# A change to a kernel

A Trainium2 kernel in raw Bass. Each change is traced through the code before it is run; then its result is given, and at the end why.

## The inputs

From the reference program:

~~~python
D_MODEL = 1024
BATCH = 1
SEQ = 256
DEPTH = 2
N_A_LAYERS = DEPTH // 2
N_B_LAYERS = DEPTH - N_A_LAYERS
D_SSM = D_MODEL
SSM_GROUP = 16
N_GROUPS = D_SSM // SSM_GROUP
STATE = 64
N_HEADS = 16
HEAD_DIM = 64
D_ATT = N_HEADS * HEAD_DIM
D_FF = 2816
CONV_W = 3
Q_BLOCK = 128
EPS = 1e-6
DT_MIN = 1e-3
DT_MAX = 1e-1
N_HEADS_A = 16
N_KV_A = 4
HEAD_DIM_A = 64
WINDOW = 128
N_HEADS_B = 8
KEY_DIM_B = 128
VAL_DIM_B = 128
CONV_K = 4
CHUNK = 64
NUM_BUCKETS = 32
MAX_DISTANCE = 128
DN_ALPHA = (2 * DEPTH) ** 0.25
DN_BETA = (8 * DEPTH) ** -0.25
LN_EPS = 1e-5
NORM_EPS = 1e-6
NEG_INF = -1e30
Q_A = N_HEADS_A * HEAD_DIM_A
KV_W = N_KV_A * HEAD_DIM_A
QK_B = N_HEADS_B * KEY_DIM_B
V_B = N_HEADS_B * VAL_DIM_B
CONV_CH = 2 * QK_B + V_B
SPLIT_SIZES = (Q_A, KV_W, KV_W, CONV_CH, N_HEADS_B, N_HEADS_B, V_B, 2 * D_MODEL)
N_IN = sum(SPLIT_SIZES)
SPLIT_POINTS = tuple(int(s) for s in np.cumsum(SPLIT_SIZES)[:-1])
_drawn_inputs = setup_inputs
def setup_inputs(seed=0):
    out = dict(first_inputs(seed))
    for name, value in second_inputs(seed + 1).items():
        if name != "x":
            out[name + "_2"] = value
    return out
def setup_inputs(seed=0):
    import zlib
    import numpy as np
    out = dict(_drawn_inputs(seed))
    spreads = {}
    factors = {'norm_mix': 5.139,
     'norm_ffn': 2.668,
     'norm_kv': 5.112,
     'norm_final': 2.723,
     'ssm_a_re': 8.0,
     'ssm_b_re': 3.231,
     'ssm_b_im': 3.204,
     'ssm_c_re': 3.255,
     'ssm_c_im': 3.207,
     'ffn_conv_b': 7.917,
     'dn_norm_g_2': 6.942,
     'sinks_2': 8.0,
     'rel_bias_2': 3.131}
    for name, (base, spread) in spreads.items():
        noise = np.random.default_rng([zlib.crc32(name.encode()), seed]).standard_normal(out[name].shape)
        drawn = base * np.exp(spread * noise) if base else spread * noise
        out[name] = __import__('jax').numpy.asarray(drawn.astype(out[name].dtype))
    for name, factor in factors.items():
        out[name] = (out[name] * factor).astype(out[name].dtype)
    return out
~~~

## The kernel

This version passes the check below. Parts that the changes do not touch are left out, as marked.

~~~python
import math
from contextlib import ExitStack
import numpy as np
import concourse.bass as bass
from concourse import mybir
F32 = mybir.dt.float32
F32R = mybir.dt.float32r
ALU = mybir.AluOpType
ACT = mybir.ActivationFunctionType
AX_X = mybir.AxisListType.X
P = 128
SEQ = 256
D = 1024
KT = D // P
# ... lines 15 to 23 left out
GROUPS, GH, ST = 64, 16, 64
PAIRS = GROUPS // 2
# ... lines 26 to 28 left out
RING = 4
HEADS, HD = 16, 64
# ... lines 31 to 39 left out
PK, PN = 4, 512
RAW, SPL = 2, 3
TRP = 4
# ... lines 43 to 51 left out
C_ID, C_LE, C_GE, C_GT, C_ONE = (i * P for i in range(5))
# ... lines 53 to 97 left out
def plan():
    panels, gemms = [], {}
# ... lines 100 to 107 left out
        gemms[name] = cols
# ... lines 109 to 143 left out
def build(nc, T, out):
    panels, gemms = plan()
    n_panels = len(panels)
    es = ExitStack()
    with es:
        def sb(name, shape, dt=F32, stack=es):
            return stack.enter_context(nc.sbuf_tensor(name, shape, dt))
        sems = {}
        def sem(name):
            if name not in sems:
                sems[name] = es.enter_context(nc.semaphore(name))
            return sems[name]
        raw = sb("raw", [P, RAW, PK, PN])
        w_hi = sb("w_hi", [P, SPL, PK, PN], F32R)
        w_lo = sb("w_lo", [P, SPL, PK, PN], F32R)
# ... lines 159 to 164 stand in the diff
        cst = sb("cst", [P, N_CONST])
        cols = sb("cols", [P, 6, 104])
        bdw_hi = sb("bdw_hi", [P, DEPTH, KT, 16], F32R)
        bdw_lo = sb("bdw_lo", [P, DEPTH, KT, 16], F32R)
# ... lines 169 to 177 left out
        ident = const(C_ID)
        xT_hi, xT_lo = xT[:, :, 0, :], xT[:, :, 1, :]
# ... lines 180 to 185 left out
        CT = sb("CT", [P, 2, PAIRS, GH], F32, s1)
        Kbd = sb("Kbd", [P, 2, Q, P], F32, s1)
        tmpv = sb("tmpv", [P, 2, 1024], F32, s1)
        Dsel = sb("Dsel", [P, 8, GH], F32, s1)
        s1c = ExitStack()
# ... lines 191 to 197 stand in the diff
        s1a.close()
        s1b = ExitStack()
        E = sb("E", [P, 2, PAIRS, 8, 8], F32, s1b)
        s1b.close()
        s1.close()
        stage = uT[:, 0:3, :].rearrange("p a (b c) -> p (a b) c", c=P)
        c_n = gb[:, :, :].rearrange("p r (f d s) -> p r f d s", f=8, d=2)
# ... lines 205 to 213 left out
        par = tb_flat[:, 0:12 * PAIRS].rearrange("p (q k) -> p q k", k=PAIRS)
        ftab = tb_flat[0:HEADS, 12 * PAIRS:12 * PAIRS + P]
# ... lines 216 to 283 left out
        acc = [es.enter_context(nc.psum_tensor(f"acc{i}", [P, 1024], F32)) for i in range(2)]
        turn_banks = [es.enter_context(nc.psum_tensor(f"trp{i}", [P, 1024], F32)) for i in range(2)]
        trp = [turn_banks[i // 2][:, 512 * (i % 2):512 * (i % 2) + 512] for i in range(TRP)]
        ftab_d = nc.dram_tensor("ftab_d", (HEADS, P, P), F32, kind="Internal").ap()
        raw_loaded = [sem(f"raw_loaded{i}") for i in range(RAW)]
        hi_ready, lo_ready, panel_used = sem("hi_ready"), sem("lo_ready"), sem("panel_used")
        acc_ready = sem("acc_ready")
        acc_freed = [sem("acc_freed0"), sem("acc_freed1")]
        use, filled = {}, {}
        n_use = n_fill = 0
        def uses(name, count, gemm=None):
            nonlocal n_use, n_fill
            use[name] = n_use
            for j in range(count):
                if gemm:
                    filled[n_use] = (panel_used, gemms[gemm][j][-1] + 1)
                else:
                    n_fill += 1
                    filled[n_use] = (acc_ready, n_fill)
                n_use += 1
# ... lines 304 to 306 left out
        def up_uses(name):
            nonlocal n_use
            use[name] = n_use
            for j, ps in enumerate(gemms[name]):
# ... lines 311 to 314 left out
                for _ in range(2 if j in MERGED else 1):
                    filled[n_use] = (panel_used, ps[-1] + 1)
                    n_use += 1
        def place(name, j):
# ... lines 319 to 329 stand in the diff
        up_uses("up0"), gemm_uses("down0")
        spots = {}
        def turn_spot(name, k):
            spots[name] = k, 1 + sum(at == k for at, _ in spots.values())
        gemm_uses("q"), gemm_uses("k")
        uses("z0", 1), turn_spot("z1", 0), turn_spot("z2", 1), uses("z3", 1)
# ... lines 336 to 368 left out
        def y_tiles(f, n=1):
            return A4(use["y"] + f // 4)[:, f % 4:f % 4 + n]
        def wait_filled(eng, u):
            eng.wait_ge(*filled[u])
        def freed(u):
            return acc_freed[u % 2], 1
        tsplits = {}
        def tsplit_no(name):
# ... lines 377 to 383 stand in the diff
                tsplit_no(f"{name}_{i}")
        norms = {n: i for i, n in enumerate(
            ["mix0", "ffn0", "mix1", "ffn1", "final"] + [f"ln{j}_{i}" for i in range(DEPTH) for j in range(3)])}
        naturals = {n: i for i, n in enumerate(["final"] + [f"ln{j}_{i}" for i in range(DEPTH) for j in range(3)])}
# ... lines 388 to 409 left out
        def A4(u, f=4):
            return acc[u % 2][:, :].rearrange("p (n t) -> p n t", n=f)
# ... lines 412 to 432 left out
        def bc(ap, axis, n):
            a = ap.unsqueeze(axis)
            shape = list(a.shape)
            shape[axis] = n
            return a.to_broadcast(shape)
# ... lines 438 to 445 left out
        def wait_evacuated(eng, u):
            eng.wait_ge(acc_freed[u % 2], u // 2 + 1)
# ... lines 448 to 453 left out
        def _(sp):
# ... lines 455 to 462 left out
            def output_map():
                for r, name in enumerate(("ssm_c_re", "ssm_c_im")):
                    for dup in range(2):
                        sp.dma_start(c_n[:, r, :, dup, :], T[name][0].rearrange("(f q) h p -> (q h) f p", q=8)).then_inc(sem("ssm_c_in"), 16)
# ... lines 467 to 473 left out
            for p, (w, index, k0, kt, (c0, c1)) in enumerate(panels):
# ... lines 475 to 485 left out
                if p >= RAW:
                    sp.wait_ge(lo_ready, p - RAW + 1)
# ... lines 488 to 491 left out
                if c1 == c0 + half:
                    sp.dma_start(slot, src[:, :, c0:c0 + PN]).then_inc(raw_loaded[p % RAW], 32)
                else:
                    sp.dma_start(slot[:, :, 0:half], src[:, :, c0:c0 + half]).then_inc(raw_loaded[p % RAW], 16)
                    sp.dma_start(slot[:, :, half:PN], src[:, :, c1:c1 + half]).then_inc(raw_loaded[p % RAW], 16)
# ... lines 497 to 502 left out
        def _(pool):
# ... lines 504 to 514 left out
            def inverse_root(name):
                for t in range(TT):
                    one = slice(t, t + 1)
# ... lines 518 to 523 stand in the diff
                if name == "final":
                    pool.dma_start(gb[:, 0, :], T["norm_final"].partition_broadcast(P)).then_inc(sem("gain_in"), 32)
                else:
# ... lines 527 to 529 left out
            def natural(name, before):
                n = naturals[name]
                pool.wait_ge(lo_ready, gemms[before][0][0] + SPL)
# ... lines 533 to 541 left out
                pool.sem_inc(sem("xnat_ready"), 1)
# ... lines 543 to 549 left out
            for i in range(DEPTH):
                inverse_root(f"ln0_{i}")
                natural(f"ln0_{i}", f"win{i}")
                for c in range(PORTIONS):
                    hs, n = slice(c * PORTION, (c + 1) * PORTION), PORTIONS * i + c
                    pool.wait_ge(lo_ready, gemms[f"win{i}"][0][0] + SPL + 2 + c)
# ... lines 556 to 559 left out
                    tt(biasL[:, hs, :], biasL[:, hs, :], bc(const(C_NEGU), 1, PORTION), ALU.add).then_inc(sem("bias_ready"), 1)
# ... lines 561 to 573 left out
        def _(act):
            step = Steps(act, "act_steps")
            A = nc.scalar.activation
            act.dma_start(ident, T["const_masks"][:, C_ID:C_ID + P]).then_inc(sem("ident_in"), 16)
# ... lines 578 to 584 left out
            def split_hi(p):
                if p >= n_panels:
                    return
                act.wait_ge(raw_loaded[p % RAW], 32 * (p // RAW + 1))
                if p >= SPL:
                    act.wait_ge(panel_used, p - SPL + 1)
                kt = panels[p][3]
                A(w_hi[:, p % SPL, 0:kt, :], raw[:, p % RAW, 0:kt, :], ACT.Copy).then_inc(hi_ready, 1)
# ... lines 593 to 601 left out
            def tsplit(name, gain=None, bias=None, groups=range(4), to=xT):
                to_hi = to[:, :, 0, :]
                for g in groups:
                    n = 4 * tsplits[name] + g
                    act.wait_ge(sem("turned"), n + 1)
                    tr = trp[n % TRP][:, :].rearrange("p (k t) -> p k t", k=2)
                    if gain is None:
                        A(to_hi[:, 2 * g:2 * g + 2, :], tr, ACT.Copy).then_inc(sem("xhi_ready"), 2)
                        continue
                    for k in range(2):
# ... lines 612 to 616 left out
                        ins.then_inc(sem("xhi_ready"), 1)
            def ffn(f):
                def gate(j, u):
# ... lines 620 to 623 left out
                    if j in MERGED:
                        act.wait_ge(panel_used, gemms[f"up{f}"][j][-1] + 1)
                        for half, v in enumerate(bank_parts(f"up{f}", j)):
                            A(folds[:, j % 2, 2 * half:2 * half + 2], v[:, :, 1], ACT.Copy).then_inc(sem("fold_copied"), 1)
# ... lines 628 to 640 left out
                def hidden(j, u):
# ... lines 642 to 645 left out
                    A(hT_hi[:, 2 * j:2 * j + 2, :], hbuf[:, (f * 11 + j) % 2], ACT.Copy).then_inc(sem("hhi_ready"), 1)
                gemm(f"up{f}", gate, hidden)
                gemm(f"down{f}", lambda j, u: None)
            u = use["par"]
            wait_filled(act, u)
            step(A(par[:, 0:2, :], acc[u % 2][:, 0:2 * PAIRS].rearrange("p (q k) -> p q k", q=2), ACT.Copy))
# ... lines 652 to 658 stand in the diff
                n = sum(q[1] for q in parts)
                ins = A(cols[:, i, 0:n], acc[u % 2][:, i * P:i * P + n], ACT.Copy)
                if i < 5:
                    step(ins)
# ... lines 663 to 684 stand in the diff
                    of = A4(u).rearrange("p f (c q j) -> p j f q c", c=8, q=8)
                    for at in range(Q):
                        ins = A(uT[:, 4 * j:4 * j + 4, at * NC_:at * NC_ + NC_].rearrange("p f (q c) -> p f q c", c=8), of[:, at], ACT.Copy)
# ... lines 688 to 692 left out
            def token_lags(half, ks):
                fs = slice(4 * half, 4 * half + 4)
                for k in ks:
                    for lag in range(Q):
# ... lines 697 to 732 stand in the diff
                    act.wait_ge(sem("Bm_ready"), 4)
# ... lines 734 to 740 stand in the diff
                driven(f)
                if f % 2:
                    turned_inputs(f + 3)
                    turned_inputs(f + 4)
            for f in range(4, 8):
                driven(f)
            split_hi(4)
            split_hi(5)
            act.wait_ge(sem("K_ready"), 4)
            A(lags.rearrange("p f l h -> p (f l h)"), trp[0][:, :], ACT.Copy).then_inc(sem("lags_ready"), 1)
            act.wait_ge(sem("masks_in"), 16)
            act.wait_ge(sem("lags_ready"), 1)
            def within(h):
# ... lines 754 to 757 left out
                for g in range(8):
                    A(Kbds[h % 2][:, :, :, g * GH:g * GH + GH], lags[:, 2 * h:2 * h + 2], ACT.Copy, scale=const(C_PAIR + g, 1)).then_inc(sem("Kbd_ready"), 1)
# ... lines 760 to 762 left out
            act.wait_ge(sem("ftab_stored"), 16)
            for q in range(4):
                act.wait_ge(sem("chunks_filled"), 4 * (q + 1))
                of = turn_banks[q % 2][:, :].rearrange("p (a n h) -> p a n h", a=2, h=GH)[:, :, 0:4 * Q]
                A(by_chunks[:, q].rearrange("p (n a h) -> p a n h", a=2, h=GH), of, ACT.Copy).then_inc(sem("chunks_copied"), 1)
# ... lines 768 to 777 left out
                A(xT_hi[:, 2 * q:2 * q + 2, :], y_gelu[q % 2], ACT.Copy).then_inc(sem("yhi_ready"), 1)
# ... lines 779 to 796 left out
            def queries(j, u):
                wait_filled(act, u)
                A(qT[:, 4 * j:4 * j + 4, :], A4(u), ACT.Copy, scale=HD ** -0.5).then_inc(*freed(u))
                if j == 0:
                    tsplit("kv", *gain_of("kv"))
            def keys_out(j, u):
                wait_filled(act, u)
                A(kT[:, 4 * j:4 * j + 4, :], A4(u), ACT.Copy).then_inc(*freed(u))
            def values_out(j):
                u = use[f"v{j}"]
                wait_filled(act, u)
                A(vn_[:, :, j * PN:(j + 1) * PN], A2(u), ACT.Copy).then_inc(*freed(u))
# ... lines 809 to 818 left out
            def weights(i):
                act.wait_ge(*spot_freed(f"rem{i}"))
                A(zS[:, 2 * i:2 * i + 2, :], zS[:, 2 * i:2 * i + 2, :], ACT.Exp).then_inc(sem("w_ready"), 1)
# ... lines 822 to 833 left out
            for j in range(2):
                u = use["oT"] + j
                wait_filled(act, u)
                A(xT_hi[:, 4 * j:4 * j + 4, :], A4(u), ACT.Copy).then_inc(sem("ohi_ready"), 1)
# ... lines 838 to 841 left out
            for i in range(DEPTH):
                ffn(2 + 2 * i)
                tsplit(f"ln0_{i}", *gain_of(f"ln0_{i}"))
                def win(j, u):
                    if j < CONV_COLS:
                        wait_filled(act, u)
                        for n in range(4):
                            c = 4 * j + n
                            A(qkT[:, c, :], A4(u)[:, n], ACT.Copy, scale=cols[:, 4 + i, 3 * CONV_T + c:3 * CONV_T + c + 1]).then_inc(sem("tap4_ready"), 1)
                    elif j < CONV_COLS + 2:
                        wait_filled(act, u)
                        c = 4 * (j - CONV_COLS)
                        A(qaT[:, c:c + 4, :], A4(u), ACT.Copy, scale=HD ** -0.5).then_inc(*freed(u))
                    else:
# ... lines 856 to 860 left out
                        A(va[:, :, :], acc[u % 2][:, 512:1024].rearrange("p (t n) -> p t n", t=TT), ACT.Copy).then_inc(*freed(u))
# ... lines 862 to 881 left out
                A(sm[:, 8], b[:, :, 0:8], ACT.Exp, scale=-1.0).then_inc(sem("beta_exp"), 1)
# ... lines 883 to 892 left out
                A(sums, trp[0][0:2 * DH, 0:SEQ], ACT.Ln, bias=cst[0:2 * DH, C_EPS:C_EPS + 1]).then_inc(sem("logs_ready"), 1)
# ... lines 894 to 1007 left out
        def _(dve):
# ... lines 1009 to 1013 left out
            def split_lo(p):
                if p >= n_panels:
                    return
                dve.wait_ge(hi_ready, p + 1)
                kt = panels[p][3]
                V_.tensor_tensor(w_lo[:, p % SPL, 0:kt, :], raw[:, p % RAW, 0:kt, :], w_hi[:, p % SPL, 0:kt, :].bitcast(F32),
                                 ALU.subtract).then_inc(lo_ready, 1)
# ... lines 1021 to 1067 left out
            def tsplit(name, gain=None, bias=None, groups=range(4), to=xT):
                to_hi, to_lo = to[:, :, 0, :], to[:, :, 1, :]
                for g in groups:
                    n = 4 * tsplits[name] + g
                    dve.wait_ge(sem("xhi_ready"), 2 * n + 2)
                    tr = trp[n % TRP][:, :].rearrange("p (k t) -> p k t", k=2)
                    ks = slice(2 * g, 2 * g + 2)
                    if gain is None:
                        V_.tensor_tensor(to_lo[:, ks, :], tr, to_hi[:, ks, :].bitcast(F32), ALU.subtract).then_inc(sem("xlo_ready"), 2)
# ... lines 1077 to 1083 left out
                    for k in range(2):
# ... lines 1085 to 1087 left out
                        V_.scalar_tensor_tensor(to_lo[:, kk, :], tr[:, k], gain[:, kk:kk + 1], leading[:, k],
                                                ALU.mult, ALU.subtract).then_inc(sem("xlo_ready"), 1)
            def add_to_x(name, to, eps, center=False, scale=None, nat=None):
                def add(u, j, ts):
                    xs = x[:, ts, j * PN:j * PN + PN]
# ... lines 1093 to 1122 left out
            def turned(name, to=xT):
# ... lines 1124 to 1127 left out
            def ffn(f, to, eps, center=False, scale=None, nat=None):
                def gate(j, u):
                    hn = f * 11 + j
                    h, (g, up) = hbuf[:, hn % 2], up_tiles(f, j)
                    if j in MERGED:
# ... lines 1133 to 1140 left out
                        else:
                            ins.then_inc(*freed(u + 1))
                            dve.wait_ge(sem("gate_folded"), n)
                            dve.sem_inc(*freed(u))
# ... lines 1145 to 1158 left out
                def hidden(j, u):
# ... lines 1160 to 1162 left out
                    V_.tensor_tensor(hT_lo[:, ts_, :], hbuf[:, hn % 2], hT_hi[:, ts_, :].bitcast(F32), ALU.subtract).then_inc(sem("hlo_ready"), 1)
# ... lines 1164 to 1166 left out
            def pr(i):
                return par[:, i, :]
            V_.memset(Bm[ST:P, :, :, :, 0:GH].rearrange("p r k l h -> p (r k l) h"), 0.0).then_inc(sem("Bm_cleared"), 1)
            for t in range(TT):
                dve.wait_ge(sem(f"x_in{t}"), 16)
                statistics(0, t, t + 1)
# ... lines 1173 to 1186 stand in the diff
            dve.sem_inc(sem("mag_in"), 1)
            do(ts(pr(6), pr(4), 1 / TWO_PI, MAGIC, ALU.mult, ALU.add))
            do(ts(pr(6), pr(6), -MAGIC, None, ALU.add))
            for part in two_pi_parts():
                do(stt(pr(4), pr(6), -part, pr(4), ALU.mult, ALU.add))
            do(ts(pr(4), pr(4), 3.1415925, -3.1415925, ALU.min, ALU.max))
            dve.sem_inc(sem("angle_ready"), 1)
# ... lines 1194 to 1201 stand in the diff
            def powers(to, of, n, by):
                t1, t2 = (tmpv[:, i, 0:n * 2 * PAIRS].rearrange("p (n r k) -> p n r k", n=n, r=2) for i in range(2))
                v = W[:, of:of + n]
                step(tt(t1, v[:, :, 0:3:2, :], bc(bc(W[:, by, 0, :], 1, 2), 1, n), ALU.mult))
                do(tt(t2, v[:, :, 2::-2, :], bc(W[:, by, 1:3, :], 1, n), ALU.mult))
                do(tt(W[:, to:to + n, 0:3:2, :], t1, t2, ALU.add))
                negated(to, to + n)
            dve.wait_ge(sem("trig_ready"), 3)
# ... lines 1210 to 1230 left out
            def input_rows(g):
                ks = slice(8 * g, 8 * g + 8)
# ... lines 1233 to 1237 left out
                for r in range(2):
                    for a in range(2):
                        rows = slice(a * ST, a * ST + ST)
                        step(tt(Bm[rows, r, ks, :, a * GH:a * GH + GH].rearrange("p k l h -> p l k h"), deep[0][rows, r], deep[1][rows, r], ALU.add))
                step.settle()
                dve.sem_inc(sem("Bm_ready"), 1)
# ... lines 1244 to 1252 stand in the diff
            powers(A16, A8_, 1, A8_)
            powers(A32, A16, 1, A16)
            dve.wait_ge(sem("masks_in"), 16)
            wait_evacuated(dve, use["cols"])
            tt(Dsel[:, :, :], bc(const(C_SAME, GH), 1, 8), bc(cols[:, 0, 40:48], 2, GH), ALU.mult).then_inc(sem("Dsel_ready"), 1)
# ... lines 1258 to 1278 left out
            for g in range(4):
                output_rows(g)
                dve.wait_ge(sem("bu_copied"), 2 * (g + 1))
                ks = slice(8 * g, 8 * g + 8)
                if g == 3:
                    dve.sem_inc(sem("CA_ready"), 1)
                advance(V1[:, :, ks], bq[:, :, ks, 0::2], bq[:, :, ks, 1::2], A4_, ks)
            advance(V2, V1[:, :, :, 0::2], V1[:, :, :, 1::2], A8_)
            advance(V3.unsqueeze(3), V2[:, :, :, 0:1], V2[:, :, :, 1:2], A16)
            def output_rest(q):
                dve.wait_ge(sem("yhi_ready"), q + 1)
                ks = slice(2 * q, 2 * q + 2)
                V_.tensor_tensor(xT_lo[:, ks, :], y_gelu[q % 2], xT_hi[:, ks, :].bitcast(F32), ALU.subtract).then_inc(sem("ylo_ready"), 1)
            split_lo(4)
            step(V_.memset(E[:, :, :, 0, 0], 0.0))
            do(V_.tensor_copy(E[:, :, :, 0, 1], V3[:, :, :, 0]))
            t1, t2 = (tmpv[:, i, 0:2 * PAIRS].rearrange("p (r k) -> p r k", r=2) for i in range(2))
            for c in range(2, 8):
                e = E[:, :, :, 0, c - 1]
                step(tt(t1, e, bc(W[:, A32, 0, :], 1, 2), ALU.mult))
# ... lines 1299 to 1304 left out
            for g in range(4):
                ks = slice(8 * g, 8 * g + 8)
                advance(E[:, :, ks, 1::2], E[:, :, ks, 0::2], bq[:, :, ks, 0::2], A4_, ks)
                dve.sem_inc(sem("E_ready"), 1)
# ... lines 1309 to 1315 left out
            def glu(j, u):
                h, xs = hbuf[:, j % 2], x[:, :, j * PN // 2:(j + 1) * PN // 2]
                if j < 3:
# ... lines 1319 to 1321 left out
                    V_.tensor_tensor(xs, xs, h, ALU.add).then_inc(sem("glu_added"), 1)
# ... lines 1323 to 1355 left out
            def remainders(i):
                dve.wait_ge(*spot_filled(f"rem{i}"))
                hs = slice(2 * i, 2 * i + 2)
                V_.tensor_tensor(zS[:, hs, :], zS[:, hs, :], spot_heads(f"rem{i}"), ALU.subtract).then_inc(spot_freed(f"rem{i}")[0], 1)
# ... lines 1360 to 1378 left out
            for j in range(2):
                u = use["oT"] + j
                dve.wait_ge(sem("ohi_ready"), j + 1)
                V_.tensor_tensor(xT_lo[:, 4 * j:4 * j + 4, :], A4(u), xT_hi[:, 4 * j:4 * j + 4, :].bitcast(F32), ALU.subtract).then_inc(*freed(u))
# ... lines 1383 to 1387 left out
            for i in range(DEPTH):
# ... lines 1389 to 1391 left out
                def short_conv(j, u):
                    if j == SIDE - 1:
                        t = use[f"bdT{i}"]
                        wait_filled(dve, t)
                        V_.tensor_copy(narrow, acc[t % 2][0:16, 0:SEQ]).then_inc(*freed(t))
# ... lines 1397 to 1416 left out
                V_.tensor_tensor(sm[:, 1], b[:, :, 8:16], bc(row[:, i, 1, :], 1, TT), ALU.add).then_inc(*freed(u))
                step(V_.tensor_scalar(nsnk[:, i], snk[:, i], -1.0, None, ALU.mult))
                wait_evacuated(dve, u)
                dve.sem_inc(sem("dt_raw"), 1)
# ... lines 1421 to 1424 left out
                V_.scalar_tensor_tensor(sm[:, 3], sm[:, 3], -1.0, bc(sm[:, 9, 0, :], 1, TT), ALU.mult, ALU.mult).then_inc(sem("g_ready"), 1)
                def scores(n):
# ... lines 1427 to 1441 left out
                    V_.tensor_tensor(r[2], bc(snk[:, i, hs], 2, 2), r[1], ALU.add).then_inc(sem("s_shifted"), 1)
# ... lines 1443 to 1621 left out
                for t in range(TT):
# ... lines 1623 to 1627 left out
                    V_.tensor_tensor(g, g, trp[2 + t][:, :], ALU.mult).then_inc(sem("a1_gated"), 1)
# ... lines 1629 to 1654 left out
        def _(pe):
            mm = nc.tensor.matmul
            def claim(u):
                if u >= 2:
                    pe.wait_ge(acc_freed[u % 2], u // 2)
                return acc[u % 2]
# ... lines 1661 to 1665 left out
            def features(name, j, u, src, n0=0, n1=4, arriving=None):
                out = A4(u)
                claim(u)
                for i, p in enumerate(gemms[name][j]):
                    pe.wait_ge(lo_ready, p + 1)
                    _, _, k0, kt, _ = panels[p]
                    if arriving and j == 0:
                        for k in range(kt):
                            arriving.leading(k0 + k)
                            for w in (w_hi, w_lo):
                                for n in range(4):
                                    mm(out[:, n], w[:, p % SPL, k, n * P:n * P + P], src[0][:, k0 + k, :], start=i == k == 0 and w is w_hi and n % 2 == 0,
                                       stop=False, skip_group_check=True)
                            if k % 2 == 0:
                                continue
                            for kk in (k - 1, k):
                                arriving.rest(k0 + kk)
                                for n in range(4):
                                    ins = mm(out[:, n], w_hi[:, p % SPL, kk, n * P:n * P + P], src[1][:, k0 + kk, :], start=False,
                                             stop=i == len(gemms[name][j]) - 1 and kk == kt - 1, skip_group_check=True)
                        ins.then_inc(panel_used, 1)
                        continue
                    for n in range(n0, n1):
                        for k in range(kt):
                            c = slice(n * P, n * P + P)
                            w = (w_hi[:, p % SPL, k, c], w_lo[:, p % SPL, k, c])
                            a = (src[0][:, k0 + k, :], src[1][:, k0 + k, :])
                            ins = product(out[:, n], (w, a), i == 0 and k == 0 and n % 2 == 0, i == len(gemms[name][j]) - 1 and k == kt - 1)
                    if n1 == 4:
                        ins.then_inc(panel_used, 1)
                    else:
                        values(name, j, u, src, p, i)
            def values(name, j, u, src, p, i):
# ... lines 1699 to 1706 left out
                ins.then_inc(panel_used, 1)
            def tokens(name, j, u, src, ready=None, arriving=None):
                out = A2(u)
                claim(u)
                for i, p in enumerate(gemms[name][j]):
                    pe.wait_ge(lo_ready, p + 1)
# ... lines 1713 to 1716 left out
                    if arriving and j == 0:
# ... lines 1718 to 1730 left out
                        ins.then_inc(panel_used, 1)
# ... lines 1732 to 1746 left out
                    ins.then_inc(panel_used, 1)
            def by_halves(ps, out, src):
                pe.wait_ge(lo_ready, ps[-1] + 1)
                for t in range(TT):
                    tok = slice(t * P, t * P + P)
                    for p in ps:
# ... lines 1753 to 1757 left out
                        if t:
                            ins.then_inc(panel_used, 1)
                    if t == 0:
                        ins.then_inc(sem("first_tokens"), 1)
            xs, hT = (xT_hi, xT_lo), (hT_hi, hT_lo)
            class Arriving:
                def __init__(self, name, between=None):
                    self.at, self.between = 8 * tsplits[name], between
                def leading(self, k):
                    pe.wait_ge(sem("xhi_ready"), self.at + k + 1)
                def rest(self, k):
                    pe.wait_ge(sem("xlo_ready"), self.at + k + 1)
# ... lines 1770 to 1772 left out
            def turn(name, src, groups=range(4)):
                for g in groups:
                    n = 4 * tsplits[name] + g
                    if n >= TRP:
                        pe.wait_ge(sem("xlo_ready"), 2 * (n - TRP + 1))
                    for k in range(2):
                        for t in range(TT):
                            ins = nc.tensor.transpose(trp[n % TRP][:, (2 * k + t) * P:(2 * k + t + 1) * P],
                                                      src[:, t, (2 * g + k) * P:(2 * g + k + 1) * P], ident)
# ... lines 1782 to 1788 stand in the diff
                    for g in range(4):
                        if t and g == 2:
                            pe.wait_ge(sem("xn_ready"), XN * norms[name] + XN)
# ... lines 1792 to 1798 stand in the diff
                    if turns.index((name, j)):
                        pe.wait_ge(sem("turn_freed"), turns.index((name, j)))
                else:
                    claim(u)
                    claim(u + 1)
                out = bank_parts(name, j)
                for i, p in enumerate(gemms[name][j]):
                    pe.wait_ge(lo_ready, p + 1)
# ... lines 1807 to 1813 left out
                    ins.then_inc(panel_used, 1)
# ... lines 1815 to 1828 left out
            for h in range(2):
                ins = mm(a[h * ST:h * ST + ST, 2 * PAIRS:3 * PAIRS], pn[:, 2, h:h + 1].to_broadcast([PAIRS, ST]), cst[0:PAIRS, C_ID:C_ID + PAIRS],
                         start=True, stop=True, skip_group_check=True)
            ins.then_inc(acc_ready, 1)
            pe.wait_ge(sem("cols_in"), 16 * sum(len(t) for t in COLUMN_TILES[:2]))
            pe.wait_ge(sem("conv_cols_in"), 16 * len(COLUMN_TILES[2:]))
            a = claim(use["cols"])
            for i, parts in enumerate(COLUMN_TILES):
# ... lines 1837 to 1879 stand in the diff
                        ins = mm(o[:, k, r], BT[:, f % RING, k, r, :], u_lags[:, 4 * f + k, :], start=k == r == 0, stop=True, skip_group_check=True)
                ins.then_inc(sem("bu_filled"), 1)
            def response(f):
                o = trp[0][:, :].rearrange("p (f l h) -> p f l h", f=8, l=Q)
                for lag in range(Q):
                    for r in range(2):
# ... lines 1886 to 1893 stand in the diff
                    turned_inputs(2 * g + 3)
                if g == 0:
# ... lines 1896 to 1908 left out
            wait_evacuated(pe, use["ssm_in0"])
            wait_evacuated(pe, use["ssm_in1"])
# ... lines 1911 to 1944 left out
            def gated_inputs(q):
# ... lines 1946 to 1948 left out
                pe.wait_ge(lo_ready, p + 1)
# ... lines 1950 to 1958 left out
                if q % 2:
                    ins.then_inc(panel_used, 1)
# ... lines 1961 to 2017 left out
            for j in range(2):
# ... lines 2019 to 2028 left out
                ins.then_inc(acc_ready, 1)
            for j in range(2):
                tokens("o", j, use["o"] + j, xs, lambda k0, kt: wait_evacuated(pe, use["oT"] + k0 // 4))
# ... lines 2032 to 2319 left out
~~~

## The check

Each version is built for the chip and then run in the instruction-level simulator with its race detector on. The run must end, and the outputs must be finite and agree with the reference within bounds. A version can fail by a data race, a semaphore race, a deadlock, NaN or inf, wrong values, a read of memory that it has not written, or a refusal by the build. The simulator fills memory that was never written with NaN and refuses most reads of bytes that still belong to an earlier tile. The race detector takes semaphore waits and drains, with what follows from them, as order. Queue order serves between TensorE's matmuls and transposes, except in the row-tile case below; on another engine it does not order a compute instruction's write after an earlier compute instruction's read, whatever the distance. It also counts as data races, when nothing orders them, two engines on one PSUM bank and 32-partition quadrant, reads included; two matmuls from different row tiles of one tiling mode into one bank and quadrant; and two Pool instructions in which different Q7 cores both read or both write the same 16 partitions, the cores being counted from each operand's start partition. A wait on an engine's compute instruction covers its earlier compute instructions. Most reads of SBUF or PSUM bytes last written under another tensor's name are refused, padding included.

## Change 1, to the kernel above

~~~diff
--- before.py
+++ after.py
@@ -159,6 +159,9 @@
         s0 = ExitStack()
         CA = sb("CA", [P, 4, Q, 2, P], F32, s0)
         s0.close()
+        s0a = ExitStack()
+        xf = sb("xf", [P, KT, SEQ], F32, s0a)
+        s0a.close()
         xT = sb("xT", [P, KT, 2, SEQ], F32R)
         x = sb("x", [P, TT, D])
         xn = sb("xn", [P, TT, D])
@@ -191,7 +194,6 @@
         bsel = sb("bsel", [BUCKETS, P], F32, s1c)
         relb = sb("relb", [BUCKETS, HEADS], F32, s1c)
         pn = sb("pn", [PAIRS, 3, P], F32, s1c)
-        xf = sb("xf", [P, KT, SEQ], F32, s1c)
         s1c.close()
         s1a = ExitStack()
         BT = sb("BT", [P, RING, 4, 2, P], F32, s1a)
@@ -319,11 +321,11 @@
             return pairs_at[name, j] if (name, j) in pairs_at else use[name] + j
         uses("par", 1)
         uses("cols", 1)
+        uses("ftab", 1)
         gemm_uses("ssm_in0")
         gemm_uses("ssm_in1")
-        uses("CT", 1)
-        uses("ftab", 1)
-        uses("BT", 8)
+        uses("CT", 2)
+        uses("BT", 6)
         use["y"] = n_use
         n_use += 2
         gemm_uses("glu")
@@ -377,7 +379,7 @@
             if name not in tsplits:
                 tsplits[name] = len(tsplits)
             return tsplits[name]
-        for name in ["mix0", "ffn0", "mix1", "kv", "ffn1", "final"]:
+        for name in ["ffn0", "mix1", "kv", "ffn1", "final"]:
             tsplit_no(name)
         for i in range(DEPTH):
             for name in ["ln0", "delta", "mixed", "ln1"] + ["ln2"] * (i < DEPTH - 1):
@@ -518,6 +520,9 @@
                     pool.wait_ge(sem("var_ready"), TT * norms[name] + t + 1)
                     tt(nrm[:, 3, one], nrm[:, 0, one], nrm[:, 1, one], ALU.pow).then_inc(sem("root_ready"), 1)
             inverse_root("mix0")
+            for p in range(4):
+                pool.wait_ge(panel_used, p + 1)
+                pool.sem_inc(lo_ready, 1)
             pool.wait_ge(sem("ftab_stored"), 16)
             order = list(naturals)
             def load_gain(name):
@@ -652,7 +657,7 @@
             A(par[:, 2, :], acc[u % 2][:, 2 * PAIRS:3 * PAIRS], ACT.Exp).then_inc(*freed(u))
             step.settle()
             act.sem_inc(sem("par_ready"), 1)
-            split_hi(0)
+            act.sem_inc(hi_ready, 4)
             u = use["cols"]
             wait_filled(act, u)
             for i, parts in enumerate(COLUMN_TILES):
@@ -663,22 +668,22 @@
             step.settle()
             ins.then_inc(*freed(u))
             wait_evacuated(act, u)
+            u = use["ftab"]
+            wait_filled(act, u)
+            A(ftab, acc[u % 2][0:HEADS, 0:P], ACT.Copy).then_inc(*freed(u))
+            wait_evacuated(act, u)
+            act.dma_start(ftab_d, bc(ftab, 1, P)).then_inc(sem("ftab_stored"), 16)
+            act.wait_ge(sem("mag_in"), 1)
+            A(par[:, 5, :], par[:, 3, :], ACT.Exp).then_inc(sem("trig_ready"), 1)
             gain, _ = gain_of("mix0")
             for g in range(4):
-                act.wait_ge(sem("turned"), 4 * tsplits["mix0"] + g + 1)
-                for k in range(2 * g, 2 * g + 2):
-                    A(xT_hi[:, k, :], trp[g][:, k % 2 * SEQ:(k % 2 + 1) * SEQ], ACT.Copy, scale=gain[:, k:k + 1]).then_inc(sem("xhi_ready"), 1)
+                act.wait_ge(sem("first_turned"), g + 1)
                 for k in range(2 * g, 2 * g + 2):
                     A(xf[:, k, :], trp[g][:, k % 2 * SEQ:(k % 2 + 1) * SEQ], ACT.Copy, scale=gain[:, k:k + 1]).then_inc(sem("xfull_ready"), 1)
                 if g == 1:
-                    split_hi(1)
-            act.wait_ge(sem("mag_in"), 1)
-            A(par[:, 5, :], par[:, 3, :], ACT.Exp).then_inc(sem("trig_ready"), 1)
-            act.wait_ge(sem("angle_ready"), 1)
-            A(par[:, 11, :], par[:, 4, :], ACT.Sin).then_inc(sem("trig_ready"), 1)
-            A(par[:, 6, :], par[:, 4, :], ACT.Sin, scale=0.5).then_inc(sem("trig_ready"), 1)
-            act.wait_ge(hi_ready, 2)
-            act.sem_inc(hi_ready, 2)
+                    act.wait_ge(sem("angle_ready"), 1)
+                    A(par[:, 11, :], par[:, 4, :], ACT.Sin).then_inc(sem("trig_ready"), 1)
+                    A(par[:, 6, :], par[:, 4, :], ACT.Sin, scale=0.5).then_inc(sem("trig_ready"), 1)
             def ssm_in(j):
                 def evacuate(_, u):
                     wait_filled(act, u)
@@ -697,36 +702,34 @@
                         to = u_lags[32 * lag:32 * lag + 32, 16 * half + k:16 * half + 16:4, :]
                         of = uT[32 * k:32 * k + 32, fs, (Q - 1 - lag) * NC_:(Q - lag) * NC_]
                         A(to, of, ACT.Copy).then_inc(sem("U_ready"), 1)
+            def turned_inputs(f):
+                if f < 2:
+                    act.wait_ge(sem("BT_turned"), f + 1)
+                    A(BT[:, f].rearrange("p k r m -> p (k r m)"), turn_banks[f][:, :], ACT.Copy).then_inc(sem("BT_copied"), 1)
+                    return
+                u = use["BT"] + f - 2
+                wait_filled(act, u)
+                if f >= RING:
+                    act.wait_ge(sem("bu_filled"), f - RING + 1)
+                A(BT[:, f % RING].rearrange("p k r m -> p (k r m)"), acc[u % 2][:, :], ACT.Copy).then_inc(*freed(u))
             ssm_in(0)(0, use["ssm_in0"])
             wait_evacuated(act, use["ssm_in0"])
             token_lags(0, range(4))
+            for f in range(2):
+                turned_inputs(f)
             ssm_in(1)(0, use["ssm_in1"])
             for r in range(2):
-                if r == 0:
-                    wait_filled(act, use["CT"])
-                else:
-                    act.wait_ge(sem("CT1_turned"), 1)
-                v = (turn_banks[1] if r else acc[use["CT"] % 2])[:, :].rearrange("p (f k a h) -> p f k a h", f=8, k=4, a=2)
+                u = use["CT"] + r
+                wait_filled(act, u)
+                v = acc[u % 2][:, :].rearrange("p (f k a h) -> p f k a h", f=8, k=4, a=2)
                 for a in range(2):
                     rows = slice(a * ST, a * ST + ST)
                     step(A(CT[rows, r].rearrange("p (f k) h -> p f k h", f=8), v[rows, :, :, a, :], ACT.Copy, scale=-1.0 if r else 1.0))
                 step.settle()
-                if r == 0:
-                    act.sem_inc(*freed(use["CT"]))
+                act.sem_inc(*freed(u))
             act.sem_inc(sem("CT_ready"), 1)
-            u = use["ftab"]
-            wait_filled(act, u)
-            A(ftab, acc[u % 2][0:HEADS, 0:P], ACT.Copy).then_inc(*freed(u))
-            wait_evacuated(act, u)
-            act.dma_start(ftab_d, bc(ftab, 1, P)).then_inc(sem("ftab_stored"), 16)
             act.wait_ge(sem("bdw_in"), 16)
             A(bdw_hi[:, :, :, :], bdw[:, :, :, :], ACT.Copy).then_inc(sem("bdw_hi_ready"), 1)
-            def turned_inputs(f):
-                u = use["BT"] + f
-                wait_filled(act, u)
-                if f >= RING:
-                    act.wait_ge(sem("bu_filled"), f - RING + 1)
-                A(BT[:, f % RING].rearrange("p k r m -> p (k r m)"), acc[u % 2][:, :], ACT.Copy).then_inc(*freed(u))
             def driven(f):
                 act.wait_ge(sem("bu_filled"), f + 1)
                 if f == 4:
@@ -734,7 +737,7 @@
                     act.wait_ge(sem("bdw_ready"), 1)
                 A(bu[:, :, 4 * f:4 * f + 4, :], trp[1 + f % 3][:, :].rearrange("p (k r c) -> p r k c", k=4, r=2), ACT.Copy).then_inc(sem("bu_copied"), 1)
             wait_evacuated(act, use["ssm_in1"])
-            for f in range(4):
+            for f in range(2, 4):
                 turned_inputs(f)
             for f in range(4):
                 token_lags(1, range(f, f + 1))
@@ -1173,14 +1176,6 @@
                 statistics(1, t, t + 1)
                 moments(t, EPS, False)
             norm("mix0")
-            split_lo(0)
-            def input_rests(groups):
-                for g in groups:
-                    ks = slice(2 * g, 2 * g + 2)
-                    dve.wait_ge(sem("xhi_ready"), 2 * g + 2)
-                    dve.wait_ge(sem("xfull_ready"), 2 * g + 2)
-                    V_.tensor_tensor(xT_lo[:, ks, :], xf[:, ks, :], xT_hi[:, ks, :].bitcast(F32), ALU.subtract).then_inc(sem("xlo_ready"), 2)
-            input_rests(range(2))
             dve.wait_ge(sem("par_ready"), 1)
             wait_evacuated(dve, use["par"])
             do(tt(par[:, 3:5, :], par[:, 0:2, :], bc(pr(2), 1, 2), ALU.mult))
@@ -1194,8 +1189,6 @@
             do(tt(par[:, 7:9, :], par[:, 0:2, :], par[:, 0:2, :], ALU.mult))
             do(tt(pr(9), pr(7), pr(8), ALU.add))
             step(V_.reciprocal(pr(9), pr(9)))
-            split_lo(1)
-            input_rests(range(2, 4))
             def negated(q0, q1):
                 w = W[:, q0:q1]
                 do(ts(w[:, :, 1:4:2, :], bc(w[:, :, 2, :], 2, 2), -1.0, None, ALU.mult))
@@ -1244,9 +1237,6 @@
             dve.wait_ge(sem("Bm_cleared"), 2)
             for g in range(4):
                 input_rows(g)
-            dve.wait_ge(panel_used, gemms["ssm_in1"][0][-1] + 1)
-            dve.wait_ge(lo_ready, 2)
-            dve.sem_inc(lo_ready, 2)
             dve.wait_ge(sem("bdw_hi_ready"), 1)
             V_.tensor_tensor(bdw_lo[:, :, :, :], bdw[:, :, :, :], bdw_hi[:, :, :, :].bitcast(F32), ALU.subtract).then_inc(sem("bdw_ready"), 1)
             powers(A8_, A4_, 1, A4_)
@@ -1782,7 +1772,8 @@
                     ins.then_inc(sem("turned"), 1)
             def turn_norm(name):
                 if name != "mix0":
-                    pe.wait_ge(sem("xlo_ready"), 8 * tsplits[name])
+                    if tsplits[name]:
+                        pe.wait_ge(sem("xlo_ready"), 8 * tsplits[name])
                     stay_warm(trp[3], 2)
                 for t in range(TT):
                     pe.wait_ge(sem("xn_ready"), XN * norms[name] + t + 1)
@@ -1792,7 +1783,7 @@
                         for k in range(2):
                             ins = nc.tensor.transpose(trp[g][:, (2 * k + t) * P:(2 * k + t + 1) * P], xn[:, t, (2 * g + k) * P:(2 * g + k + 1) * P], ident)
                         if t:
-                            ins.then_inc(sem("turned"), 1)
+                            ins.then_inc(sem("first_turned" if name == "mix0" else "turned"), 1)
             def merged(name, j):
                 u = place(name, j)
                 if u is None:
@@ -1837,43 +1828,42 @@
                 n = sum(q[1] for q in parts)
                 ins = nc.tensor.transpose(a[:, i * P:i * P + n], stage[0:n, i, :], cst[0:n, C_ID:C_ID + n])
             ins.then_inc(acc_ready, 1)
-            turn_norm("mix0")
-            features("ssm_in0", 0, use["ssm_in0"], xs, arriving=Arriving("mix0"))
-            out = A4(use["ssm_in1"])
-            claim(use["ssm_in1"])
-            pe.wait_ge(sem("xfull_ready"), KT)
-            for p in gemms["ssm_in1"][0]:
-                pe.wait_ge(raw_loaded[p % RAW], 32 * (p // RAW + 1))
-                _, _, k0, kt, _ = panels[p]
-                for n in range(4):
-                    for k in range(kt):
-                        ins = mm(out[:, n], raw[:, p % RAW, k, n * P:n * P + P], xf[:, k0 + k, :], start=k0 + k == 0 and n % 2 == 0,
-                                 stop=k0 + k == KT - 1, skip_group_check=True)
-                ins.then_inc(panel_used, 1)
-            pe.wait_ge(sem("ssm_c_in"), 64)
-            for r in range(2):
-                a = turn_banks[1] if r else claim(use["CT"])
-                for f in range(8):
-                    ins = nc.tensor.transpose(a[:, f * P:f * P + P], c_n[:, r, f].rearrange("p a b -> p (a b)"), ident)
-                ins.then_inc(*((sem("CT1_turned"), 1) if r else (acc_ready, 1)))
             pe.wait_ge(sem("buckets_in"), 32)
             a = claim(use["ftab"])
             mm(a[0:HEADS, 0:P], relb[:, :], bsel[:, :], start=True, stop=True).then_inc(acc_ready, 1)
+            turn_norm("mix0")
+            def inputs(name, between=None):
+                out = A4(use[name])
+                claim(use[name])
+                for p in gemms[name][0]:
+                    pe.wait_ge(raw_loaded[p % RAW], 32 * (p // RAW + 1))
+                    _, _, k0, kt, _ = panels[p]
+                    for k in range(kt):
+                        pe.wait_ge(sem("xfull_ready"), k0 + k + 1)
+                        for n in range(4):
+                            ins = mm(out[:, n], raw[:, p % RAW, k, n * P:n * P + P], xf[:, k0 + k, :], start=k0 + k == 0 and n % 2 == 0,
+                                     stop=k0 + k == KT - 1, skip_group_check=True)
+                    ins.then_inc(panel_used, 1)
+                    if between and k0 == 0:
+                        between()
             def turned_inputs(f):
-                a = claim(use["BT"] + f)
+                a = turn_banks[f] if f < 2 else claim(use["BT"] + f - 2)
                 if f % 2 == 0:
                     pe.wait_ge(sem("Bm_ready"), f // 2 + 1)
                 for k in range(4):
                     for r in range(2):
                         at = (2 * k + r) * P
                         ins = nc.tensor.transpose(a[:, at:at + P], Bm[:, r, 4 * f + k].rearrange("p l c -> p (l c)"), ident)
-                ins.then_inc(acc_ready, 1)
+                ins.then_inc(*((sem("BT_turned"), 1) if f < 2 else (acc_ready, 1)))
             def driven(f):
                 if f >= 3:
                     pe.wait_ge(sem("bu_copied"), f - 2)
                 if f % 4 == 0:
                     pe.wait_ge(sem("U_ready"), 16 * (f // 4 + 1))
-                wait_evacuated(pe, use["BT"] + f)
+                if f < 2:
+                    pe.wait_ge(sem("BT_copied"), f + 1)
+                else:
+                    wait_evacuated(pe, use["BT"] + f - 2)
                 o = trp[1 + f % 3][:, :].rearrange("p (k r c) -> p k r c", k=4, r=2)
                 for k in range(4):
                     for r in range(2):
@@ -1886,8 +1876,17 @@
                         for k in range(4):
                             rows, pair = slice(32 * k, 32 * k + 32), 4 * f + k
                             mm(o[rows, f, lag, :], Bm[:, r, pair, lag, :], CT[:, r, pair, :], start=lag == f == r == 0, stop=r == 1, skip_group_check=True)
-            turned_inputs(0)
-            turned_inputs(1)
+            def two_turned():
+                turned_inputs(0)
+                turned_inputs(1)
+            inputs("ssm_in0")
+            inputs("ssm_in1", two_turned)
+            pe.wait_ge(sem("ssm_c_in"), 64)
+            for r in range(2):
+                a = claim(use["CT"] + r)
+                for f in range(8):
+                    ins = nc.tensor.transpose(a[:, f * P:f * P + P], c_n[:, r, f].rearrange("p a b -> p (a b)"), ident)
+                ins.then_inc(acc_ready, 1)
             for g in range(4):
                 if g < 3:
                     turned_inputs(2 * g + 2)
~~~

### Trace

1. Hunks in order.
- `xf` (8·256·4 = 8192 B) moves from `s1c` to `s0a`, closed before `xT`; its base is that of `CA` and `xT`.
- `uses`: `ftab` moves before `ssm_in0`, `CT` takes 2 uses, `BT` takes 6.
- `mix0` leaves the `tsplits` list.
- Pool: four pairs of `wait_ge(panel_used, p + 1)` and `sem_inc(lo_ready, 1)`.
- ACT: `sem_inc(hi_ready, 4)` replaces two splits; `ftab` goes earlier; only `xf` is written from `trp`; BT 0 and 1 come from `turn_banks`; CT 1 comes from acc.
- DVE: `split_lo(0)`, `split_lo(1)`, `input_rests` and the `lo_ready` increment of 2 go.
- PE: `first_turned`; both input products read `raw` and `xf`; `two_turned` runs inside `ssm_in1`; CT goes into acc.

2. Does `xf` collide with `CA` or `xT`? ACT writes `xf`, and PE reads it up to the last `ssm_in1` panel. The removed DVE wait on `panel_used` once stood before `output_rows`. DVE still has `dve.wait_ge(sem("bdw_hi_ready"), 1)`. ACT issues that producer after `ssm_in(1)`, which waits `filled[4]`, that is `panel_used` 4. `CA` is written after that, and `xT` after `CA` as in the old order. Closed by the `bdw_hi_ready` wait.

3. Uses: par 0, cols 1, ftab 2, ssm_in0 3, ssm_in1 4, CT 5 and 6, BT 7 to 12, y 13 and 14. `acc_ready` targets are par 1, cols 2, ftab 3, CT 4 and 5, BT 6 to 11. PE increments in that order, since BT 0 and 1 raise `BT_turned` instead. Claims: ssm_in0 waits `acc_freed1` ≥ 1 (cols); ssm_in1 waits `acc_freed0` ≥ 2 (par, ftab); CT 0 waits `acc_freed1` ≥ 2 (ssm_in0); CT 1 waits `acc_freed0` ≥ 3 (ssm_in1); BT 2 waits `acc_freed1` ≥ 3 (CT 0). All are released by ACT in this order. The parity of y flips, but `y_tiles` goes through `A4(use["y"] + f // 4)`, so it follows.

4. PSUM turn banks. `two_turned` writes all four `trp` slices. PE has by then passed `xfull_ready` ≥ 8 in `inputs("ssm_in0")`, so the ACT reads of `trp` are complete. `driven(0)` writes `trp[1]` after `BT_copied` ≥ 1, and `driven(1)` writes `trp[2]` after ≥ 2. `response` reads `CT`, whose `CT_ready` follows both BT copies on ACT, though its wait is left out. BT overlays the `s1c` tensors: ACT waited for ftab's fill, so PE's reads of `relb` and `bsel` are over.

5. Does the earlier PE/ACT order deadlock? ACT waits `mag_in`, which DVE raises after `par_ready`; then `first_turned` 1 and 2; then `angle_ready`; then the Sins give `trig_ready` 3. DVE builds `Bm` and raises `Bm_ready` 1, needed by `turned_inputs(0)`. PE waits for it after panel 2, with the first panels already issued. `buckets_in` is awaited before `mix0`; the issuing lines are left out. No printed cycle.

6. `tsplits`: ffn0 becomes 0. Mix0's 4 `turned`, 8 `xhi_ready` and 8 `xlo_ready` increments disappear together with its number, so `4 * tsplits[name]` stays consistent. `turn_norm("ffn0")` skips a wait of value 0. Closed.

7. Raw slots. Panels 0 to 3 are read directly by PE. Slot reuse on SP is `sp.wait_ge(lo_ready, p - RAW + 1)`. Panel 2 needs 1, given by Pool after `panel_used` 1; panel 3 needs 2; panel 4 needs 3, given after `panel_used` 3, when panel 2 in slot 0 has been read; panel 5 needs 4. The data order holds as long as the fourth count is Pool's.

8. Is the fourth count always Pool's? Before the change every `lo_ready` increment came from DVE, in queue order. Now 1 to 4 come from Pool and the next from `split_lo(4)` on DVE. Its wait is `dve.wait_ge(hi_ready, p + 1)`, so ≥ 5. ACT gave 4 early; the fifth comes from `split_hi(4)`, which waits `raw_loaded[0]` ≥ 96 and `panel_used` ≥ 2. Panel 4's load followed SP's `lo_ready` ≥ 3, so this chain proves only Pool's third increment.

9. Try a tie through `panel_used` 4. ACT and DVE are behind it, by `ssm_in(1)` and `bdw_hi_ready`. Pool's fourth increment is also behind it, as a separate instruction after its own wait. Being after the same event does not order them with each other. If Pool is slow, counts 1 to 3 are Pool's, DVE's `split_lo(4)` makes 4, and SP's wait for panel 5 is met by it. DVE's increment is not ordered after SP's wait either: SP issued panel 4 before that wait. So `lo_ready` ≥ 4 can be met by two different increments. The removed lines `dve.wait_ge(panel_used, ...)` and `dve.sem_inc(lo_ready, 2)` avoided this by keeping one engine. A DVE wait on a later Pool event would close it; none is printed before `split_lo(4)`, and lines 1258 to 1278 are left out.

10. `hi_ready` early: its increments are all ACT's, and its printed waiter is `split_lo(p)` for p ≥ 4. Closed.

11. `ftab_stored` on Pool. Formerly ACT issued that DMA after both CT evacuations, so Pool's wait also implied that PE had finished reading `c_n`, which lies in `gb`. Now the DMA precedes `mix0`, and Pool's newest wait is `panel_used` 4, before PE's CT transposes. `load_gain` writes `gb[:, 0, :]` with no wait printed in front of its DMA. If its first call comes right after, the DMA races with the transposes of `c_n`. The call site is left out (527 to 529 or 543 to 549), so this is possible but not shown.

12. Weighing: memory aliasing, acc accounting and turn banks close. Step 8's unordered increments rest on printed lines and hold on every schedule, since order is missing rather than timing. Step 11 is a possible data race, earlier in time, depending on an unseen call. The forecast is a semaphore race on `lo_ready`, with the `gb` race as the runner-up.

Verdict before the run: it fails with a semaphore race (chance of passing: 23 in 100).

### Result

The version failed with a semaphore race.

~~~text
SemaphoreRace: DVE (I-3783) increments semaphore 103:lo_ready from 4 to 5 and is not ordered after SP (I-79)'s wait for it >= 4, which can be met by Pool (I-870) (incremented it to 4) and also by this update: on hardware the wait may pass after either.
~~~

## Trying a fix

Steps 8 and 9 found it: DVE I-3783 is `split_lo(4)`, taking `lo_ready` from 4 to 5, unordered after Pool I-870's fourth increment, which SP I-79 counts. DVE must first wait for those four. Step 11's possible race on `gb` is mended too, through `CT_ready`.

~~~diff
--- before.py
+++ after.py
@@ -525,4 +525,5 @@
                 pool.sem_inc(lo_ready, 1)
             pool.wait_ge(sem("ftab_stored"), 16)
+            pool.wait_ge(sem("CT_ready"), 1)
             order = list(naturals)
             def load_gain(name):
@@ -1238,4 +1239,5 @@
             for g in range(4):
                 input_rows(g)
+            dve.wait_ge(lo_ready, 4)
             dve.wait_ge(sem("bdw_hi_ready"), 1)
             V_.tensor_tensor(bdw_lo[:, :, :, :], bdw[:, :, :, :], bdw_hi[:, :, :, :].bitcast(F32), ALU.subtract).then_inc(sem("bdw_ready"), 1)
~~~

Pool alone supplies counts 1 to 4, so DVE's fifth follows every increment that SP counts. DVE waits after all four `Bm_ready` increments, and Pool reaches its fourth without DVE's later work, so no printed cycle appears. `CT_ready` puts the gain load behind the reads of `c_n`, as the old order did. The flipped parity of later accumulator uses and the left-out `gb` lines remain the main risks. Chance of passing: 70 in 100.

The patched version passed the check.

The pass confirms the `lo_ready` repair in the check; the patched version was not run on a chip. The wait cures the fault but stands earlier than needed: just before `split_lo(4)` would do, leaving the `bdw_lo` work and the powers free of Pool. The `CT_ready` hunk rests on a left-out `load_gain` call and no run tested it alone, so neither the `gb` race nor its cure is proven.

## Why change 1 failed

An increment that a wait did not count is safe when it is ordered after the wait, or after the increments that the wait counted. The message applies the first half; the second follows from how a count wait is met, and it is the one the repair supplies. Before the change one engine made every increment.

By the code, the data would likely survive on a chip (not run): `bdw_hi_ready` already put `split_lo(4)` behind PE's read of panel 3 in raw slot 1.

The trace in hindsight. The forecast was right. Step 8 decided it, and step 9 finished it. Slot counts, `raw_loaded[0]` ≥ 96 and acc uses recount correctly.

Step 2's "`xT` after `CA` as in the old order" holds only for the later writes of `xT`: the old kernel also wrote `xT` for mix0, before `CA`, through the removed `A(xT_hi[:, k, :], ...)` and `input_rests`. Its closure by `bdw_hi_ready` still holds.

Step 11's `gb` doubt rested on a left-out call. The patched version adds a wait there, so its pass does not settle whether the race existed. Steps 4, 5 and 9 also leaned on left-out lines; for step 9 the message confirms that no ordering wait stood there.

To carry over. When the first increments of a shared semaphore move to another engine, check that the old producer's next increment is ordered after each wait that does not count it, or else after the new producer's increments that such a wait counts. Being after the same event as those increments is not enough.
